# Moving the causal mask of the stick-breaking heads from PE matmuls on the log-weights to a VectorE step on the exponentiated weights

A Trainium2 kernel in raw Bass, reviewed for correctness before it was run.

## The reference

~~~python
import jax, jax.numpy as jnp
from jax import lax
import numpy as np
import jax
import jax.numpy as jnp
D_MODEL = 1024
BATCH = 1
SEQ = 512
DEPTH = 1
CONV_WIDTH = D_MODEL
CONV_K = 3
HEAD_DIM = 64
N_Q_HEADS = 8
N_KV_HEADS = 2
GQA_GROUP = N_Q_HEADS // N_KV_HEADS
WINDOW = 128
BLOCK = WINDOW
ROPE_THETA = 10000.0
Q_WIDTH = N_Q_HEADS * HEAD_DIM
KV_WIDTH = N_KV_HEADS * HEAD_DIM
D_FF = 2816
FFN_CONV_K = 3
EPS = 1e-5
IN_SIZES = (CONV_WIDTH, CONV_WIDTH, CONV_WIDTH, Q_WIDTH, KV_WIDTH, KV_WIDTH, D_MODEL, D_MODEL)
IN_WIDTH = sum(IN_SIZES)
IN_SPLITS = tuple(int(c) for c in np.cumsum(IN_SIZES)[:-1])
def rmsnorm(x, w):
    xf = x.astype(jnp.float32)
    xf = xf * lax.rsqrt(jnp.mean(xf * xf, axis=-1, keepdims=True) + EPS)
    return xf.astype(x.dtype) * w
def causal_dwconv(v, w, b=None):
    k_taps = w.shape[0]
    s = v.shape[1]
    vp = jnp.pad(v, ((0, 0), (k_taps - 1, 0), (0, 0)))
    y = sum(w[i] * vp[:, i:i + s] for i in range(k_taps))
    if b is not None:
        y = y + b
    return y
def rope_tables(positions, dtype):
    inv_freq = ROPE_THETA ** (-jnp.arange(0, HEAD_DIM, 2, dtype=jnp.float32) / HEAD_DIM)
    ang = positions.astype(jnp.float32)[..., None] * inv_freq
    return jnp.cos(ang)[:, :, None, :].astype(dtype), jnp.sin(ang)[:, :, None, :].astype(dtype)
def apply_rope(x, cos, sin):
    x1, x2 = jnp.split(x, 2, axis=-1)
    return jnp.concatenate([x1 * cos - x2 * sin, x2 * cos + x1 * sin], axis=-1)
def sliding_window_attention(q, k, v, sinks):
    b, s = q.shape[:2]
    nb = s // BLOCK
    qb = q.reshape(b, nb, BLOCK, N_KV_HEADS, GQA_GROUP, HEAD_DIM)
    def with_prev(t):
        tb = t.reshape(b, nb, BLOCK, N_KV_HEADS, HEAD_DIM)
        prev = jnp.pad(tb[:, :-1], ((0, 0), (1, 0), (0, 0), (0, 0), (0, 0)))
        return jnp.concatenate([prev, tb], axis=2)
    kk, vv = with_prev(k), with_prev(v)
    scale = HEAD_DIM ** -0.5
    scores = jnp.einsum('bnqhgd,bnkhd->bnhgqk', qb, kk).astype(jnp.float32) * scale
    q_pos = jnp.arange(BLOCK)[:, None] + BLOCK
    k_pos = jnp.arange(2 * BLOCK)[None, :]
    rel = q_pos - k_pos
    band = (rel >= 0) & (rel < WINDOW)
    not_pad = (jnp.arange(nb)[:, None, None] > 0) | (k_pos[None] >= BLOCK)
    valid = band[None] & not_pad
    scores = jnp.where(valid[None, :, None, None], scores, -jnp.inf)
    sink = sinks.astype(jnp.float32).reshape(N_KV_HEADS, GQA_GROUP)[None, None, :, :, None, None]
    m = jnp.maximum(jnp.max(scores, axis=-1, keepdims=True), sink)
    p = jnp.exp(scores - m)
    denom = jnp.sum(p, axis=-1, keepdims=True) + jnp.exp(sink - m)
    probs = (p / denom).astype(v.dtype)
    out = jnp.einsum('bnhgqk,bnkhd->bnqhgd', probs, vv)
    return out.reshape(b, s, Q_WIDTH)
def first_inputs(seed: int = 0) -> dict:
    key = jax.random.key(seed)
    ks = jax.random.split(key, 20)
    f32 = jnp.float32
    def nrm(k, shape, scale):
        return jax.random.normal(k, shape, f32) * scale
    x = jax.random.normal(ks[0], (BATCH, SEQ, D_MODEL), f32)
    positions = jnp.broadcast_to(jnp.arange(SEQ, dtype=jnp.int32), (BATCH, SEQ))
    return {
        "x": x,
        "positions": positions,
        "norm_mix_w": 1.0 + nrm(ks[1], (DEPTH, D_MODEL), 0.02),
        "w_in": nrm(ks[2], (DEPTH, D_MODEL, IN_WIDTH), D_MODEL ** -0.5),
        "b_in": nrm(ks[3], (DEPTH, IN_WIDTH), 0.02),
        "conv_mix_w": nrm(ks[4], (DEPTH, CONV_K, CONV_WIDTH), CONV_K ** -0.5),
        "w_conv_out": nrm(ks[5], (DEPTH, CONV_WIDTH, D_MODEL), CONV_WIDTH ** -0.5),
        "w_attn_out": nrm(ks[6], (DEPTH, Q_WIDTH, D_MODEL), Q_WIDTH ** -0.5),
        "b_attn_out": nrm(ks[7], (DEPTH, D_MODEL), 0.02),
        "sinks": nrm(ks[8], (DEPTH, N_Q_HEADS), 1.0),
        "w_mix_out": nrm(ks[9], (DEPTH, D_MODEL, D_MODEL), D_MODEL ** -0.5),
        "norm_ffn_w": 1.0 + nrm(ks[10], (DEPTH, D_MODEL), 0.02),
        "w_ffn_up": nrm(ks[11], (DEPTH, D_MODEL, 2 * D_FF), D_MODEL ** -0.5),
        "ffn_conv_w": nrm(ks[12], (DEPTH, FFN_CONV_K, D_FF), FFN_CONV_K ** -0.5),
        "ffn_conv_b": nrm(ks[13], (DEPTH, D_FF), 0.02),
        "w_ffn_down": nrm(ks[14], (DEPTH, D_FF, D_MODEL), D_FF ** -0.5),
        "norm_final_w": 1.0 + nrm(ks[15], (D_MODEL,), 0.02),
    }
def first_block(x, positions, norm_mix_w, w_in, b_in, conv_mix_w, w_conv_out, w_attn_out,
              b_attn_out, sinks, w_mix_out, norm_ffn_w, w_ffn_up, ffn_conv_w, ffn_conv_b,
              w_ffn_down, norm_final_w):
    b, s, _ = x.shape
    cos, sin = rope_tables(positions, x.dtype)
    for l in range(DEPTH):
        u = rmsnorm(x, norm_mix_w[l])
        proj = u @ w_in[l] + b_in[l]
        cb, cc, cx, q, k, v, g_conv, g_attn = jnp.split(proj, IN_SPLITS, axis=-1)
        y_conv = (cb * causal_dwconv(cc * cx, conv_mix_w[l])) @ w_conv_out[l]
        q = apply_rope(q.reshape(b, s, N_Q_HEADS, HEAD_DIM), cos, sin)
        k = apply_rope(k.reshape(b, s, N_KV_HEADS, HEAD_DIM), cos, sin)
        v = v.reshape(b, s, N_KV_HEADS, HEAD_DIM)
        y_attn = sliding_window_attention(q, k, v, sinks[l]) @ w_attn_out[l] + b_attn_out[l]
        merged = jax.nn.sigmoid(g_conv) * y_conv + jax.nn.sigmoid(g_attn) * y_attn
        x = x + merged @ w_mix_out[l]
        u = rmsnorm(x, norm_ffn_w[l])
        up, gate = jnp.split(u @ w_ffn_up[l], 2, axis=-1)
        a = causal_dwconv(up, ffn_conv_w[l], ffn_conv_b[l])
        x = x + (jax.nn.silu(a) * gate) @ w_ffn_down[l]
    return rmsnorm(x, norm_final_w)
N_SB_HEADS = 8
N_FOX_HEADS = 8
SB_WIDTH = N_SB_HEADS * HEAD_DIM
FOX_WIDTH = N_FOX_HEADS * HEAD_DIM
MIX_WIDTH = SB_WIDTH + FOX_WIDTH
IN_WIDTH_2 = 3 * SB_WIDTH + 3 * FOX_WIDTH + N_FOX_HEADS
BLOCK_Q = 128
N_MOD = 9
EPS_2 = 1e-6
def rms_norm(x, gain):
    xf = x.astype(jnp.float32)
    y = xf * lax.rsqrt(jnp.mean(xf * xf, axis=-1, keepdims=True) + EPS_2)
    return (y * gain.astype(jnp.float32)).astype(x.dtype)
def modulate(h, shift, scale):
    return h * (1 + scale[:, None, :]) + shift[:, None, :]
def swiglu(h, w_gate, w_up, w_down):
    return (jax.nn.silu(h @ w_gate) * (h @ w_up)) @ w_down
def split_heads(t, n_heads):
    b, s, _ = t.shape
    return t.reshape(b, s, n_heads, HEAD_DIM).transpose(0, 2, 1, 3)
def stick_breaking_attention(q, k, v):
    seq = q.shape[2]
    scale = HEAD_DIM ** -0.5
    outs = []
    for start in range(0, seq, BLOCK_Q):
        end = start + BLOCK_Q
        z = jnp.einsum('bhqd,bhkd->bhqk', q[:, :, start:end], k[:, :, :end]).astype(jnp.float32) * scale
        mask = jnp.arange(end)[None, :] < jnp.arange(start, end)[:, None]
        log_beta = jax.nn.log_sigmoid(z)
        log_keep = jnp.where(mask, jax.nn.log_sigmoid(-z), 0.0)
        later = lax.cumsum(log_keep, axis=3, reverse=True) - log_keep
        w = jnp.where(mask, jnp.exp(log_beta + later), 0.0)
        outs.append(jnp.einsum('bhqk,bhkd->bhqd', w.astype(v.dtype), v[:, :, :end]))
    return jnp.concatenate(outs, axis=2)
def forgetting_attention(q, k, v, log_f_cum):
    seq = q.shape[2]
    scale = HEAD_DIM ** -0.5
    outs = []
    for start in range(0, seq, BLOCK_Q):
        end = start + BLOCK_Q
        z = jnp.einsum('bhqd,bhkd->bhqk', q[:, :, start:end], k[:, :, :end]).astype(jnp.float32) * scale
        z = z + log_f_cum[:, :, start:end, None] - log_f_cum[:, :, None, :end]
        mask = jnp.arange(end)[None, :] <= jnp.arange(start, end)[:, None]
        p = jax.nn.softmax(jnp.where(mask, z, -jnp.inf), axis=-1)
        outs.append(jnp.einsum('bhqk,bhkd->bhqd', p.astype(v.dtype), v[:, :, :end]))
    return jnp.concatenate(outs, axis=2)
def hybrid_mixer(h, w_in, b_f, g_q, g_k, w_o):
    proj = h @ w_in
    splits = [SB_WIDTH, 2 * SB_WIDTH, 3 * SB_WIDTH,
              3 * SB_WIDTH + FOX_WIDTH, 3 * SB_WIDTH + 2 * FOX_WIDTH, 3 * SB_WIDTH + 3 * FOX_WIDTH]
    sb_q, sb_k, sb_v, fox_q, fox_k, fox_v, fox_f = jnp.split(proj, splits, axis=-1)
    sb_out = stick_breaking_attention(split_heads(sb_q, N_SB_HEADS), split_heads(sb_k, N_SB_HEADS),
                                      split_heads(sb_v, N_SB_HEADS))
    fq = rms_norm(split_heads(fox_q, N_FOX_HEADS), g_q[None, :, None, :])
    fk = rms_norm(split_heads(fox_k, N_FOX_HEADS), g_k[None, :, None, :])
    log_f = jax.nn.log_sigmoid((fox_f + b_f).astype(jnp.float32))
    log_f_cum = jnp.cumsum(log_f, axis=1).transpose(0, 2, 1)
    fox_out = forgetting_attention(fq, fk, split_heads(fox_v, N_FOX_HEADS), log_f_cum)
    heads = jnp.concatenate([sb_out, fox_out], axis=1)
    b, _, s, _ = heads.shape
    return heads.transpose(0, 2, 1, 3).reshape(b, s, MIX_WIDTH) @ w_o
def second_inputs(seed: int = 0) -> dict:
    key = jax.random.key(seed)
    ks = jax.random.split(key, 20)
    nrm = jax.random.normal
    d_s = D_MODEL ** -0.5
    return {
        'x': nrm(ks[0], (BATCH, SEQ, D_MODEL), jnp.float32),
        'c': nrm(ks[1], (BATCH, D_MODEL), jnp.float32),
        'w_mod': nrm(ks[2], (DEPTH, D_MODEL, N_MOD * D_MODEL), jnp.float32) * (0.1 * d_s),
        'b_mod': nrm(ks[3], (DEPTH, N_MOD * D_MODEL), jnp.float32) * 0.01,
        'g_ffn1': 1.0 + 0.02 * nrm(ks[4], (DEPTH, D_MODEL), jnp.float32),
        'w1_gate': nrm(ks[5], (DEPTH, D_MODEL, D_FF), jnp.float32) * d_s,
        'w1_up': nrm(ks[6], (DEPTH, D_MODEL, D_FF), jnp.float32) * d_s,
        'w1_down': nrm(ks[7], (DEPTH, D_FF, D_MODEL), jnp.float32) * D_FF ** -0.5,
        'g_mix': 1.0 + 0.02 * nrm(ks[8], (DEPTH, D_MODEL), jnp.float32),
        'w_in': nrm(ks[9], (DEPTH, D_MODEL, IN_WIDTH_2), jnp.float32) * d_s,
        'b_f': jax.random.uniform(ks[10], (DEPTH, N_FOX_HEADS), jnp.float32, 1.0, 4.0),
        'g_q': 1.0 + 0.02 * nrm(ks[11], (DEPTH, N_FOX_HEADS, HEAD_DIM), jnp.float32),
        'g_k': 1.0 + 0.02 * nrm(ks[12], (DEPTH, N_FOX_HEADS, HEAD_DIM), jnp.float32),
        'w_o': nrm(ks[13], (DEPTH, MIX_WIDTH, D_MODEL), jnp.float32) * MIX_WIDTH ** -0.5,
        'g_ffn2': 1.0 + 0.02 * nrm(ks[14], (DEPTH, D_MODEL), jnp.float32),
        'w2_gate': nrm(ks[15], (DEPTH, D_MODEL, D_FF), jnp.float32) * d_s,
        'w2_up': nrm(ks[16], (DEPTH, D_MODEL, D_FF), jnp.float32) * d_s,
        'w2_down': nrm(ks[17], (DEPTH, D_FF, D_MODEL), jnp.float32) * D_FF ** -0.5,
    }
def second_block(x, c, w_mod, b_mod, g_ffn1, w1_gate, w1_up, w1_down, g_mix, w_in, b_f, g_q, g_k,
              w_o, g_ffn2, w2_gate, w2_up, w2_down):
    c_act = jax.nn.silu(c)
    for l in range(DEPTH):
        mod = c_act @ w_mod[l] + b_mod[l]
        sh1, sc1, ga1, sh2, sc2, ga2, sh3, sc3, ga3 = jnp.split(mod, N_MOD, axis=-1)
        h = modulate(rms_norm(x, g_ffn1[l]), sh1, sc1)
        x = x + 0.5 * (1 + ga1[:, None, :]) * swiglu(h, w1_gate[l], w1_up[l], w1_down[l])
        h = modulate(rms_norm(x, g_mix[l]), sh2, sc2)
        x = x + (1 + ga2[:, None, :]) * hybrid_mixer(h, w_in[l], b_f[l], g_q[l], g_k[l], w_o[l])
        h = modulate(rms_norm(x, g_ffn2[l]), sh3, sc3)
        x = x + 0.5 * (1 + ga3[:, None, :]) * swiglu(h, w2_gate[l], w2_up[l], w2_down[l])
    return x
def setup_inputs(seed=0):
    out = dict(first_inputs(seed))
    for name, value in second_inputs(seed + 1).items():
        if name != "x":
            out[name + "_2"] = value
    return out
def reference(
    x, positions, norm_mix_w, w_in, b_in, conv_mix_w, w_conv_out, w_attn_out, b_attn_out, sinks,
    w_mix_out, norm_ffn_w, w_ffn_up, ffn_conv_w, ffn_conv_b, w_ffn_down, norm_final_w, c_2,
    w_mod_2, b_mod_2, g_ffn1_2, w1_gate_2, w1_up_2, w1_down_2, g_mix_2, w_in_2, b_f_2, g_q_2,
    g_k_2, w_o_2, g_ffn2_2, w2_gate_2, w2_up_2, w2_down_2,
):
    x = first_block(
        x, positions, norm_mix_w, w_in, b_in, conv_mix_w, w_conv_out, w_attn_out, b_attn_out,
        sinks, w_mix_out, norm_ffn_w, w_ffn_up, ffn_conv_w, ffn_conv_b, w_ffn_down,
        norm_final_w,
    )
    return second_block(
        x, c_2, w_mod_2, b_mod_2, g_ffn1_2, w1_gate_2, w1_up_2, w1_down_2, g_mix_2, w_in_2,
        b_f_2, g_q_2, g_k_2, w_o_2, g_ffn2_2, w2_gate_2, w2_up_2, w2_down_2,
    )
_drawn_inputs = setup_inputs
def setup_inputs(seed=0):
    import zlib
    import numpy as np
    out = dict(_drawn_inputs(seed))
    spreads = {}
    factors = {'b_attn_out': 4.341,
     'sinks': 5.548,
     'norm_ffn_w': 3.777,
     'ffn_conv_b': 5.4,
     'b_mod_2': 3.639,
     'g_ffn1_2': 6.342,
     'g_mix_2': 4.565,
     'g_q_2': 8.0,
     'g_k_2': 8.0,
     'g_ffn2_2': 7.942}
    for name, (base, spread) in spreads.items():
        noise = np.random.default_rng([zlib.crc32(name.encode()), seed]).standard_normal(out[name].shape)
        drawn = base * np.exp(spread * noise) if base else spread * noise
        out[name] = jnp.asarray(drawn.astype(out[name].dtype))
    for name, factor in factors.items():
        out[name] = (out[name] * factor).astype(out[name].dtype)
    return out
~~~

## The kernel before

This version passed the check below.

Parts that the change does not touch are left out, as marked.

~~~python
from contextlib import ExitStack
import numpy as np
import concourse.bass as bass
from concourse import mybir
from concourse.alu_op_type import AluOpType as ALU
ACT = mybir.ActivationFunctionType
F32 = mybir.dt.float32
F32R = mybir.dt.float32r
I32 = mybir.dt.int32
AX_X = mybir.AxisListType.X
P = 128
SEQ = 512
TB = SEQ // P
D_MODEL = 1024
KC = D_MODEL // P
HEAD_DIM = 64
D_FF = 2816
FF_TILES = D_FF // P
FF_PARTS = (8, 8, 6)
N_SWA_HEADS = 8
IN1 = dict(cb=0, cc=1024, cx=2048, q=3072, k=3584, v=3712, gc=3840, ga=4864)
IN2 = dict(sq=0, sk=512, sv=1024, fq=1536, fk=2048, fv=2560, ff=3072)
N_FOX = 8
N_MOD = 9
MOD_TILES = N_MOD * KC
MOD_CHUNKS = N_MOD * KC
MOD_RING = 5
MOD_GROUPS = ((0, 20), (20, 32), (32, 52), (52, 72))
MOD_BANKS = [(t1 - t0) // 4 for t0, t1 in MOD_GROUPS]
EPS1 = 1e-5
EPS2 = 1e-6
MASKED = -1e30
ROPE_THETA = 10000.0
TWO_PI = 6.283185307179586
PI_A = 6.28125
PI_B = float(np.float32(TWO_PI - PI_A))
ROUND = 12582912.0
SCALE = HEAD_DIM ** -0.5
SLOTS = 4
LN_EXP = "natural_log_exp_and_others"
TRI_BANK = (0, 1, 2, 2)
TRI_COL = (0, 0, 0, 256)
TRI_OFF = (0, 512, 896, 1152)
TRI_N = (512, 384, 256, 128)
TRI = 1280
PACKED = ((0, 0, 512), (1, 512, 384), (2, 896, 384))
ATT_BANKS = ((2, 3, 4), (5, 6, 7))
N_STEPS = 8
N_SB = 4
HEAD_ORDER = (0, 1, 2, 3, 6, 4, 5, 7)
OPEN_STRIPS = 3
AUX = 7
LATE_BANK = ATT_BANKS[(N_STEPS - 1) % 2][1]
O_BANK = 7
W_N = 2 * P
VEC_TILES = (
# ... lines 57 to 60 left out
VEC = {}
# ... lines 62 to 66 left out
VEC_ROWS = [sum(n for _, n in tile) for tile in VEC_TILES]
N_VEC = sum(len(tile) for tile in VEC_TILES)
C_IDENT, C_FREQ, C_ROT, C_DUP, C_TRIU, C_TRIN, C_HEADS, C_LE, C_GT = 0, 128, 192, 320, 576, 704, 832, 960, 1088
N_FIRST = C_FREQ + 1
C_PICK = C_GT + P
N_CONST = C_PICK + 16
HALF = SEQ // 2
TURN_BANKS = 5
UNITS = []
U = {}
# ... lines 77 to 79 left out
QKV = (4, 5, 0, 1, 2, 3)
# ... lines 81 to 97 left out
N_UNITS = len(UNITS)
THIRD = [U[n] + 2 for n in ((0, "up", 0), (1, "up", 0), "gate_f", (2, "up", 0))]
MOD_AT = {}
# ... lines 101 to 104 left out
FILL = {"mix": 0, "ffn0": 1, "ffn1": 2, "mix2": 3, "heads": 4, "ffn2": 5}
N_SQ, N_SUM, N_NORM = KC + 1, KC - 1, KC + 1
SQ = {"ffn0": 0, "ffn1": 1, "mix2": 2, "ffn2": 3}
Y_FILL = {"conv": 0, "merge": 8}
# ... lines 109 to 111 left out
def constants():
# ... lines 113 to 127 left out
    return c
def slot_banks(i, n):
    return ATT_BANKS[(i + n) % 2]
def staged(i):
# ... lines 132 to 136 left out
def two_blocks(nc, d, out):
    ctx = ExitStack()
    with ctx:
        def sb(name, shape, dt=F32, stack=ctx):
            return stack.enter_context(nc.sbuf_tensor(name, shape, dt))
        def sem(name):
            return ctx.enter_context(nc.semaphore(name))
# ... lines 144 to 221 left out
        ps = ctx.enter_context(nc.psum_tensor("ps", [P, 8, SEQ], F32))
# ... lines 223 to 225 left out
        HEADS = [slice(HEAD_DIM * n, HEAD_DIM * (n + 1)) for n in range(2)]
# ... lines 227 to 270 left out
        def strip(u):
            name, c, k0, n_k = UNITS[u]
            w = d[name] if len(d[name].shape) == 2 else d[name][0]
            return w.rearrange("(k p) n -> p k n", p=P)[:, k0:k0 + n_k, c:c + P]
        def tri(banks, j):
            return ps[:, banks[TRI_BANK[j]], TRI_COL[j]:TRI_COL[j] + TRI_N[j]]
        def packed(banks):
            return [(banks[b], at, n) for b, at, n in PACKED]
        EPS_COL = {EPS1: small[:, 0:1], EPS2: small[:, 1:2], EPS1 * EPS2: small[:, 2:3]}
# ... lines 280 to 285 left out
        GAIN = {"mix": lambda c: vcol("norm_mix_w", c), "ffn0": lambda c: vcol("norm_ffn_w", c)}
        SHIFT = {"mix": None, "ffn0": None}
# ... lines 288 to 290 left out
        EPS_OF = {"mix": EPS1, "ffn0": EPS1, "ffn1": EPS1 * EPS2, "mix2": EPS2, "ffn2": EPS2}
# ... lines 292 to 309 left out
        def sync(e):
# ... lines 311 to 313 left out
            def load_strip(u):
                e.dma_start(w_raw[u % SLOTS][:, 0:UNITS[u][3], :], strip(u)).then_inc(raw_in[u % SLOTS], 16)
            e.dma_start(consts[:, 0:N_FIRST], d["consts"][:, 0:N_FIRST]).then_inc(first_in, 16)
            load_x(0)
            load_x(1)
# ... lines 319 to 322 left out
            load_strip(2)
            e.dma_start(consts[:, C_ROT:N_CONST], d["consts"][:, C_ROT:N_CONST]).then_inc(const_in, 16)
            load_strip(3)
            for t in range(1, len(VEC_TILES)):
# ... lines 327 to 341 left out
        def scalar(e):
            own = [0]
            def after_own(ins):
                ins.then_inc(act_own, 1)
                own[0] += 1
                e.wait_ge(act_own, own[0])
            cut = [0]
            def cut_hi(u):
# ... lines 350 to 424 left out
            for n, c in enumerate(QKV):
# ... lines 426 to 430 left out
                dst = q1[:, c, :] if c < 4 else (k1[:, 0, :] if c == 4 else v_t)
                e.activation(dst, ubank(u), ACT.Identity, bias=vcol("b_in", IN1["q"] // P + c)).then_inc(bank_read[u % 2], 1)
                if n < 4:
                    for v in (2 * n, 2 * n + 1):
# ... lines 435 to 556 left out
            NF = TB * N_FOX
# ... lines 558 to 582 left out
            def sb_weights(i, n):
                e.wait_ge(sb_later, 2 * i + n + 1)
                for b, at, w in packed(slot_banks(i, n)):
                    e.activation(att[n][:, at:at + w], ps[:, b, 0:w], ACT.Exp).then_inc(sb_exped, 1)
            def fox_exp(i, n):
                c0 = 4 + 16 * n
# ... lines 589 to 595 left out
            def fox_cut(i, n):
                e.wait_ge(fx_turned, 2 * (i - N_SB) + n + 1)
                for b, at, w in packed(slot_banks(i, n)):
                    e.activation(p_hi[n][:, at:at + w], ps[:, b, 0:w], ACT.Copy).then_inc(pt_hi, 1)
            def square_q(t):
# ... lines 601 to 606 left out
            def roots(i, t):
                e.wait_ge(head_total, 2 * t + 2)
                for c in range(2):
                    ins = e.activation(t_b[c][:, :], bank(slot_banks(i, 0)[1 + c]), ACT.Ln, bias=EPS_COL[EPS2], scale=1.0 / HEAD_DIM)
                after_own(ins)
                for c in range(2):
# ... lines 613 to 645 left out
            for i in range(N_SB):
# ... lines 647 to 671 left out
                e.wait_ge(at_valued, 2 * i + 2)
                e.activation(heads[:, i, :], bank(slot_banks(i, 0)[0]), ACT.Copy).then_inc(at_out, 1)
                stage_v(i + 1)
            for i in range(N_SB, N_STEPS):
# ... lines 676 to 685 left out
                if last:
                    fox_cut(i, 1)
                    cut_hi(u + 3)
                    e.wait_ge(at_valued, 2 * i + 2)
                    e.activation(u_hi[:, i, :], bank(slot_banks(i, 0)[0]), ACT.Copy).then_inc(u_hi_set, 1)
                    break
                square_q(t)
# ... lines 693 to 703 left out
                if i + 2 == N_STEPS:
                    e.activation(u_hi[:, i, :], bank(slot_banks(i, 0)[0]), ACT.Copy).then_inc(u_hi_set, 1)
                else:
                    e.activation(heads[:, i, :], bank(slot_banks(i, 0)[0]), ACT.Copy).then_inc(at_out, 1)
                stage_v(i + 1)
                if i + 2 == N_STEPS:
# ... lines 710 to 715 left out
            for c in range(KC + 1):
                if c < KC:
                    cut_hi(u0 + c + 2)
                if c:
                    dst = out_sb[:, c - 1, :]
                    e.wait_ge(out_turned, c)
                    e.activation(dst, bank(2 + (c - 1) % 4), ACT.Copy).then_inc(out_copied, 1)
        def vector(e):
            own = [0]
            def after_own(ins):
                ins.then_inc(dve_own, 1)
                own[0] += 1
                e.wait_ge(dve_own, own[0])
            cut = [0]
            def cut_lo(u):
# ... lines 731 to 754 left out
            def norm(which, first_unit):
                f = FILL[which]
                n0 = SQ[which] * N_NORM
                def low(c, cols=slice(0, SEQ), ready=None):
                    if ready is None:
                        e.wait_ge(u_hi_set, f * KC + c + 1)
                    else:
                        e.wait_ge(*ready)
                    dst, src, hi = u_lo[:, c, cols], t_b[c % 2][:, cols], f32(u_hi[:, c, cols])
                    if SHIFT[which] is None:
                        return e.tensor_tensor(dst, src, hi, ALU.subtract)
                    return e.scalar_tensor_tensor(out=dst, in0=src, scalar=SHIFT[which](c), in1=hi, op0=ALU.add, op1=ALU.subtract)
                def scaled(c, cols=slice(0, SEQ)):
                    e.scalar_tensor_tensor(out=t_b[c % 2][:, cols], in0=x[:, c, cols], scalar=GAIN[which](c), in1=rstd[:, cols],
# ... lines 769 to 783 left out
            def residual(u0, gain=None, which=None):
                for c in range(KC):
# ... lines 786 to 791 left out
                    for cols in halves:
                        if gain is None:
                            ins = e.tensor_tensor(x[:, c, cols], x[:, c, cols], ubank(u)[:, cols], ALU.add)
                        else:
                            ins = e.scalar_tensor_tensor(out=x[:, c, cols], in0=ubank(u)[:, cols], scalar=gain(c), in1=x[:, c, cols], op0=ALU.mult, op1=ALU.add)
                        ins.then_inc(bank_read[u % 2] if cols is halves[-1] else x_half, 1)
                    if which == "ffn1" and 0 <= c - 2 < MOD_BANKS[0]:
                        mod_sum(0, c - 2)
# ... lines 800 to 840 left out
            def mod_chunk(m):
# ... lines 842 to 846 left out
                else:
                    e.wait_ge(mod_taken, m)
                    e.scalar_tensor_tensor(out=acc, in0=r, scalar=c_act[:, k:k + 1], in1=acc, op0=ALU.mult, op1=ALU.add).then_inc(mod_taken, 1)
            def conv(dst, src, w_col, last_sem, bias=None):
                if bias is None:
                    after_own(e.tensor_scalar(dst, src[:, 2:2 + SEQ], w_col(2), None, ALU.mult))
                else:
                    after_own(e.tensor_scalar(dst, src[:, 2:2 + SEQ], w_col(2), bias, ALU.mult, ALU.add))
                after_own(e.scalar_tensor_tensor(out=dst, in0=src[:, 1:1 + SEQ], scalar=w_col(1), in1=dst, op0=ALU.mult, op1=ALU.add))
                e.scalar_tensor_tensor(out=dst, in0=src[:, 0:SEQ], scalar=w_col(0), in1=dst, op0=ALU.mult, op1=ALU.add).then_inc(last_sem, 1)
            e.wait_ge(pool_set, 1)
            e.tensor_copy(ones_r[:, :], ones[:, :])
            for at in (0, P):
                ins = e.tensor_copy(mask_win[:, at:at + P], ones[:, :])
            ins.then_inc(warm_set, 1)
            e.wait_ge(vec_turned, 1)
# ... lines 863 to 887 left out
            e.wait_ge(pool_set, 6)
            e.tensor_copy(ident_r[:, :], ident)
            e.tensor_copy(mask_win[:, 0:P], consts[:, C_LE:C_LE + P])
            e.tensor_copy(mask_win[:, P:2 * P], consts[:, C_GT:C_GT + P])
            e.tensor_scalar(mask_first[:, 0:P], ones[:, :], MASKED, None, ALU.mult)
            e.tensor_copy(mask_first[:, P:2 * P], consts[:, C_GT:C_GT + P])
            e.tensor_copy(tri_neg[:, :], consts[:, C_TRIN:C_TRIN + P])
            e.tensor_scalar(ones_neg[:, :], ones[:, :], -1.0, None, ALU.mult).then_inc(const_set, 1)
            e.wait_ge(first_in, 16)
            e.wait_ge(pos_landed, 16)
            after_own(e.tensor_copy(ang, pos32.bitcast(I32)))
            after_own(e.tensor_scalar(ang, ang, consts[:, C_FREQ:C_FREQ + 1], None, ALU.mult))
            for table, turn, add in ((sin_t, 0.0, 0.0), (cos_t, 0.25, TWO_PI / 4)):
                after_own(e.tensor_scalar(rnd, ang, 1.0 / TWO_PI, turn, ALU.mult, ALU.add))
# ... lines 902 to 905 left out
                if add:
                    after_own(e.tensor_scalar(table, table, add, None, ALU.add))
                e.tensor_scalar(table, table, 3.141592, -3.141592, ALU.min, ALU.max).then_inc(angle_set, 1)
            def rope(n):
                dst = q1[:, n - 1, :] if n else k1[:, 0, :]
                e.wait_ge(rotated, n + 1)
                e.wait_ge(tables_set, 2)
                e.tensor_tensor(t_b[0][:, :], bank(4 + n % 2), sin_t, ALU.mult)
                after_own(e.tensor_tensor(t_b[1][:, :], dst, cos_t, ALU.mult))
                e.tensor_tensor(dst, t_b[0][:, :], t_b[1][:, :], ALU.add).then_inc(roped, 1)
                e.wait_ge(roped, n + 1)
            for n in range(6):
# ... lines 918 to 921 left out
            def stage_heads(n, q_src, k_src, v_src):
# ... lines 923 to 925 left out
                e.tensor_tensor(k_lo2, k_src, f32(k_hi2), ALU.subtract).then_inc(q_lo_set, 1)
                if v_src is not None:
                    stage_values(n, v_src)
            def stage_values(n, v_src):
# ... lines 930 to 1012 left out
            residual(U["mix_out"], None, "ffn0")
            def ffn(f, gain=None, last=None, final=False):
                for part, tiles in enumerate(FF_PARTS):
                    u0 = U[f, "up", part]
# ... lines 1017 to 1038 left out
                            if t == 0:
                                e.wait_ge(plain_root, 1)
                            e.scalar_tensor_tensor(out=x[:, t, :], in0=x[:, t, :], scalar=vcol("norm_final_w", t), in1=plain_r,
                                                   op0=ALU.mult, op1=ALU.mult).then_inc(x_final, 1)
                        if f == 1 and part == 1 and t <= MOD_BANKS[3]:
                            if t < MOD_BANKS[3]:
                                mod_sum(3, t)
                            else:
                                mod_finish(3)
                    residual(U[f, "down", part], gain, last if part == 2 else None)
            norm("ffn0", U[0, "up", 0])
            w_col = VEC["norm_final_w"]
            after_own(e.tensor_tensor(w2e[:, :], vec[:, w_col:w_col + KC], vec[:, w_col:w_col + KC], ALU.mult))
            after_own(e.tensor_scalar(w2e[:, :], w2e[:, :], EPS2, None, ALU.add))
            e.tensor_scalar(w2_last[:, :], ones[:, :], w2e[:, KC - 1:KC], None, ALU.mult).then_inc(w2_set, 1)
            ffn(0, None, "ffn1")
            mod_finish(0)
            norm("ffn1", U[1, "up", 0])
            for k in range(MOD_BANKS[1]):
                mod_sum(1, k)
            mod_finish(1)
            ffn(1, lambda c: factor(0, c), "mix2")
            norm("mix2", U["gate_f"])
            p0 = U["proj"]
            NF = TB * N_FOX
            fa, fe, fl = (gate[:, n * NF:(n + 1) * NF] for n in range(3))
            def stage_q(q_src, n0):
                e.wait_ge(st_q_hi, n0 + 1)
                return e.scalar_tensor_tensor(out=q_lo2, in0=q_src, scalar=SCALE, in1=f32(q_hi2), op0=ALU.mult, op1=ALU.subtract)
            def stage_k(k_src, n0):
                e.wait_ge(st_q_hi, n0 + 1)
                return e.tensor_tensor(k_lo2, k_src, f32(k_hi2), ALU.subtract)
            def stage_v(i):
                u = p0 + 3 * i + 2
                e.wait_ge(st_v_hi, 2 * i + 2)
                for h in range(2):
                    cols = slice(HEAD_DIM * h, HEAD_DIM * (h + 1))
                    ins = e.tensor_tensor(v_lo[:, :, h, cols], ubank(u).rearrange("p (t n) -> p t n", n=P)[:, :, cols], f32(v_hi[:, :, h, cols]), ALU.subtract)
                ins.then_inc(bank_read[u % 2], 1)
            def sb_keep(i, n):
                e.wait_ge(sb_soft, 2 * i + n + 1)
                for b, at, w in packed(slot_banks(i, n)):
                    ins = e.scalar_tensor_tensor(out=att[n][:, at:at + w], in0=ps[:, b, 0:w], scalar=0.0, in1=att[n][:, at:at + w], op0=ALU.max, op1=ALU.add)
                ins.then_inc(sb_kept, 1)
            def sb_cut(n, ready, n0):
                first = own[0]
                for k in range(4):
                    if k < 3:
                        _, at, w = PACKED[k]
                        e.wait_ge(ready, n0 + k + 1)
                        e.tensor_copy(p_hi[n][:, at:at + w], att[n][:, at:at + w]).then_inc(dve_own, 1)
                        own[0] += 1
                    if k:
                        _, at, w = PACKED[k - 1]
                        e.wait_ge(dve_own, first + k)
                        e.tensor_tensor(p_lo[n][:, at:at + w], att[n][:, at:at + w], f32(p_hi[n][:, at:at + w]), ALU.subtract).then_inc(p_cut, 1)
            def fox_peak(i, n):
                c0 = 4 + 16 * n
                mx, nm = small[:, c0:c0 + 4], small[:, c0 + 4:c0 + 8]
                forget = f_wide[:, :, 2 * (i - N_SB) + n]
                e.wait_ge(at_scored, 2 * i + n + 1)
                for b in range(TB):
                    ins = e.tensor_reduce(mx[:, b:b + 1], tri(slot_banks(i, n), TB - 1 - b), AX_X, ALU.max)
                after_own(ins)
                after_own(e.tensor_tensor(mx, mx, forget, ALU.add))
                e.tensor_tensor(nm, forget, mx, ALU.subtract).then_inc(fx_peak, 1)
            def fox_divide(i, n):
                den = small[:, 12 + 16 * n:16 + 16 * n]
                e.wait_ge(fx_exped, 2 * (i - N_SB) + n + 1)
                after_own(e.reciprocal(den, den))
                for b in range(TB):
                    j = TB - 1 - b
                    w = att[n][:, TRI_OFF[j]:TRI_OFF[j] + TRI_N[j]]
                    ins = e.tensor_scalar(w, w, den[:, b:b + 1], None, ALU.mult)
                ins.then_inc(fx_prob, 1)
            def fox_cut(i, n):
                for k, (b, at, w) in enumerate(packed(slot_banks(i, n))):
                    e.wait_ge(pt_hi, 6 * (i - N_SB) + 3 * n + k + 1)
                    e.tensor_tensor(p_lo[n][:, at:at + w], ps[:, b, 0:w], f32(p_hi[n][:, at:at + w]), ALU.subtract).then_inc(p_cut, 1)
            def take_k(i):
                u = p0 + 3 * i + 1
                e.wait_ge(unit_done, u + 1)
                e.tensor_copy(fk[:, :], ubank(u)).then_inc(bank_read[u % 2], 1)
            def normalise(t):
                for c, (dst, g) in enumerate(((fq, "g_q_2"), (fk, "g_k_2"))):
                    e.wait_ge(head_root, 2 * t + c + 1)
                    e.scalar_tensor_tensor(out=dst[:, :], in0=dst[:, :], scalar=vcol(g, t), in1=t_b[c][:, :],
                                           op0=ALU.mult, op1=ALU.mult).then_inc(head_normed, 1)
            def stage_normed(i):
                n0 = staged(i - 1)
                stage_q(fq[:, :], n0).then_inc(st_q_lo, 1)
                stage_k(fk[:, :], n0 + 1).then_inc(st_q_lo, 1)
            def fill_head(pos):
                c = HEAD_ORDER[pos]
                e.wait_ge(u_hi_set, FILL["heads"] * KC + pos + 1)
                e.tensor_tensor(u_lo[:, c, :], heads[:, c, :], f32(u_hi[:, c, :]), ALU.subtract).then_inc(u_lo_set, 1)
            cut_lo(p0 + 2)
            stage_q(ubank(p0), 0).then_inc(bank_read[p0 % 2], 1)
            cut_lo(p0 + 3)
            stage_k(ubank(p0 + 1), 1).then_inc(bank_read[(p0 + 1) % 2], 1)
# ... lines 1139 to 1141 left out
            e.wait_ge(f_log, 1)
            e.scalar_tensor_tensor(out=fl, in0=fa, scalar=0.0, in1=fe, op0=ALU.min, op1=ALU.subtract).then_inc(f_exp, 1)
            cut_lo(p0 + 4)
            e.wait_ge(fc_summed, 1)
# ... lines 1146 to 1149 left out
            for i in range(N_SB):
# ... lines 1151 to 1161 left out
                else:
                    stage_k(ubank(u + 1), staged(i) + 1).then_inc(bank_read[(u + 1) % 2], 1)
                sb_cut(0, sb_exped, 6 * i)
                cut_lo(u + 3)
                sb_cut(1, sb_exped, 6 * i + 3)
                cut_lo(u + 4)
                if last:
# ... lines 1169 to 1171 left out
            for i in range(N_SB, N_STEPS):
# ... lines 1173 to 1181 left out
                if last:
                    fox_cut(i, 1)
                    cut_lo(u + 3)
                    e.wait_ge(u_hi_set, FILL["heads"] * KC + KC)
                    e.tensor_tensor(u_lo[:, i, :], bank(slot_banks(i, 0)[0]), f32(u_hi[:, i, :]), ALU.subtract).then_inc(u_lo_set, 1)
                    break
                cut_lo(u + 3)
# ... lines 1189 to 1193 left out
                if i + 2 == N_STEPS:
                    for pos in range(4):
                        fill_head(pos)
                    e.wait_ge(u_hi_set, FILL["heads"] * KC + 5)
                    e.tensor_tensor(u_lo[:, i, :], bank(slot_banks(i, 0)[0]), f32(u_hi[:, i, :]), ALU.subtract).then_inc(u_lo_set, 1)
                stage_v(i + 1)
                if i + 2 == N_STEPS:
# ... lines 1201 to 1205 left out
        def gpsimd(e):
# ... lines 1207 to 1219 left out
            for t in range(N_STEPS - N_SB):
                e.tensor_copy(pick[:, t, :], consts[:, C_PICK + t:C_PICK + t + 1].broadcast_to([P, P])).then_inc(pool_set, 1)
            for m in range(2 * N_SB):
                a = att[m % 2]
                e.wait_ge(sb_kept, m + 1)
                for j in range(TB):
                    blk = a[:, TRI_OFF[j]:TRI_OFF[j] + P]
                    ins = e.affine_select(out=blk, in_=blk, compare_op=ALU.is_gt, fill=0.0, base=0, pattern=[[1, P]], channel_multiplier=-1)
                    if j != 2:
                        ins.then_inc(sb_masked, 1)
# ... lines 1230 to 1242 left out
        def tensor(e):
            def mm(out_, lhsT, rhs, start, stop=True, skip=False):
                return e.matmul(out_, lhsT, rhs, start=start, stop=stop, skip_group_check=skip)
            def turn(out_, in_, n=P):
                return e.transpose(out_, in_, consts[0:n, C_IDENT:C_IDENT + n])
            def three(out_, left, right, start, stop, skip=False):
                mm(out_, left[0], right[0], start, skip, skip=skip and not start)
                mm(out_, left[0], right[1], False, skip, skip=skip)
                return mm(out_, left[1], right[0], False, stop or skip, skip=skip)
            def unit(u, acts, ready=None):
                n_k = UNITS[u][3]
                c = u % SLOTS
# ... lines 1255 to 1259 left out
                for k in range(n_k):
                    if ready:
                        e.wait_ge(ready[0], ready[1] + k + 1)
                    ins = three(ubank(u), (w_hi[c][:, k, :], w_lo[c][:, k, :]), (acts[0][:, k, :], acts[1][:, k, :]), k == 0, k == n_k - 1)
                ins.then_inc(unit_done, 1)
            def keep_busy(n, b=2):
                for _ in range(n):
                    mm(ps[:, b, 0:2 * P], ones_r[:, :], mask_win[:, :], True, True)
            def unit_pair(u, acts, ready):
                for v in (u, u + 1):
                    e.wait_ge(lo_cut, v + 1)
                    if v >= 2:
                        e.wait_ge(bank_read[v % 2], v // 2)
                for k in range(KC):
                    e.wait_ge(u_hi_set, ready + k + 1)
                    for v in (u, u + 1):
                        c = v % SLOTS
                        mm(ubank(v), w_hi[c][:, k, :], acts[0][:, k, :], k == 0, False)
                        mm(ubank(v), w_lo[c][:, k, :], acts[0][:, k, :], False, False)
                    e.wait_ge(u_lo_set, ready + k + 1)
                    for v in (u, u + 1):
                        ins = mm(ubank(v), w_hi[v % SLOTS][:, k, :], acts[1][:, k, :], False, k == KC - 1)
                        if k == KC - 1:
                            ins.then_inc(unit_done, 1)
            u_act, y_act, o_act = (u_hi, u_lo), (y_hi, y_lo), (o_hi, o_lo)
            def total(which, sums=ssum, last=ones):
                e.wait_ge(summed, (SQ[which] + 1) * N_SUM)
                for h in range(2):
                    mm(total_bank(h), ones[:, :], sums[:, half(h)], True, False)
                for h in range(2):
                    e.wait_ge(squared, SQ[which] * N_SQ + KC + h)
                    mm(total_bank(h), last[:, :], t_b[1][:, half(h)], False, True).then_inc(total_done, 1)
            def turn_half(tb, c):
                n = tb // 2 * KC + c
# ... lines 1294 to 1344 left out
            def rotate(n):
                dst = q1[:, n - 1, :] if n else k1[:, 0, :]
                u = U["qkv"] + (n + 1 if n else 0)
                e.wait_ge(bank_read[u % 2], u // 2 + 1)
                if n == 0:
                    e.wait_ge(const_in, 16)
                if n >= 2:
                    e.wait_ge(roped, n - 1)
                mm(bank(4 + n % 2), consts[:, C_ROT:C_ROT + P], dst, True, True).then_inc(rotated, 1)
            def turn_x(c):
                for v in (2 * c, 2 * c + 1):
# ... lines 1356 to 1378 left out
            for kv in range(2):
                mm(bank(2 + kv), consts[:, C_DUP + kv * P:C_DUP + (kv + 1) * P], k1[:, 0, :], True, True).then_inc(k_copied, 1)
            rotate(4)
            def both(outs, left, right, start=False):
                for n in range(2):
                    ins = mm(outs[n], left[n], right[n], start, True, skip=True)
                return ins
            def three_of_both(outs, left, right, start=False):
                both(outs, left[0], right[0], start)
                both(outs, left[0], right[1])
# ... lines 1389 to 1391 left out
            def win_scores(r):
# ... lines 1393 to 1399 left out
                for h in range(2):
                    for b in range(TB):
                        mm(regs[b][h], ident_r[:, :], (mask_win if b else mask_first)[:, :], b % 2 == 0, True, skip=True)
                for b in range(TB):
                    bs, ks = slice(b * P, (b + 1) * P), slice(max(b - 1, 0) * P, (b + 1) * P)
                    own = regs[b] if b else [reg[:, P:W_N] for reg in regs[b]]
                    ins = three_of_both(own, (of_heads(q_hi2, bs), of_heads(q_lo2, bs)), (of_heads(k_hi2, ks), of_heads(k_lo2, ks)))
                ins.then_inc(w_scored, 1)
            def win_turn(n):
                e.wait_ge(w_prob, n + 1)
                for j in range(TB):
                    for b in range(j, min(j + 2, TB)):
                        src = att_a[:, b * W_N + (0 if b > j else P):b * W_N + (P if b > j else W_N)]
                        at = (j % 2) * W_N + (b - j) * P
                        ins = turn(ps[:, 2 + 2 * (n % 2) + j // 2, at:at + P], src)
                ins.then_inc(w_turned, 1)
            def win_values(n, r, h):
# ... lines 1417 to 1420 left out
                for j in range(TB):
                    w = min(2, TB - j) * P
                    at = j * W_N
                    ins = three(ps[:, O_BANK, j * P:j * P + w], (v_hi[:, j, h, :], v_lo[:, j, h, :]), (w_p_hi[:, at:at + w], w_p_lo[:, at:at + w]),
                                h == 0 and j == 0, True, skip=True)
                ins.then_inc(w_valued, 1)
            e.wait_ge(const_set, 1)
# ... lines 1428 to 1471 left out
                    ins = turn(ps[:, 2 + k, ((t - t0) % 4) * P:((t - t0) % 4 + 1) * P], mod_acc[:, t, :])
                    if (t - t0) % 4 == 3:
                        ins.then_inc(mod_turned, 1)
            total("ffn0")
            keep_busy(18)
            ffn(0)
            e.wait_ge(summed_b, KC - 1)
            e.wait_ge(w2_set, 1)
            total("ffn1", ssum_b, w2_last)
            mm(bank(5), ones[:, :], ssum[:, :], True, False)
            mm(bank(5), ones[:, :], t_b[1][:, :], False, True).then_inc(plain_total, 1)
            mod_turn(1)
            ffn(1)
            total("mix2")
            keep_busy(18)
            p0 = U["proj"]
            u = U["gate_f"]
            NF = TB * N_FOX
            fl = gate[:, 2 * NF:3 * NF]
            def project_v(i):
                e.wait_ge(proj_v, i + 1)
                for tb in range(TB):
                    ins = turn(ps[:, (p0 + 3 * i + 2) % 2, tb * P:(tb + 1) * P], v_t[:, tb * P:(tb + 1) * P])
                ins.then_inc(pv_turned, 1)
            def sb_scores(i):
                for j in (1, 2, 3, 0):
                    js, qs = slice(j * P, (j + 1) * P), slice(j * P, SEQ)
                    if j == 0:
                        second_head_free(i)
                    ins = three_of_both([tri(slot_banks(i, n), j) for n in range(2)], (of_heads(k_hi2, js), of_heads(k_lo2, js)),
                                        (of_heads(q_hi2, qs), of_heads(q_lo2, qs)), j < 3)
                ins.then_inc(at_scored, 2)
            def second_head_free(i):
                if i == 0:
                    e.wait_ge(nf_set, 1)
                elif i + 1 == N_STEPS:
                    e.wait_ge(u_lo_set, FILL["heads"] * KC + 5)
                else:
                    e.wait_ge(at_out, i)
            def sb_suffix(i, n):
                for t in range(TB):
                    e.wait_ge(p_cut, cuts_before(i) + 3 * n + TRI_BANK[t] + 1)
                    for j in range(t + 1):
                        dst = tri(slot_banks(i, n), j)[:, (t - j) * P:]
                        for pp in (p_hi[n], p_lo[n]):
                            mm(dst, (tri_neg if t == j else ones_neg)[:, :], pp[:, TRI_OFF[t]:TRI_OFF[t] + TRI_N[t]], False, skip=True)
                for j in range(TB):
                    ins = mm(tri(slot_banks(i, n), j)[:, 0:P], ident_r[:, :], mask_win[:, 0:P], False, skip=True)
                ins.then_inc(sb_later, 1)
            def fox_scores(i):
                e.wait_ge(aux_set, 3)
                e.wait_ge(pool_set, 15)
                for b in (2, 1, 0, 3):
                    bs, ks = slice(b * P, (b + 1) * P), slice(0, (b + 1) * P)
                    if b == 3:
                        second_head_free(i)
                    regs = [tri(slot_banks(i, n), TB - 1 - b) for n in range(2)]
                    three_of_both(regs, (of_heads(q_hi2, bs), of_heads(q_lo2, bs)), (of_heads(k_hi2, ks), of_heads(k_lo2, ks)), b > 0)
                    both(regs, of_heads(pick[:, i - N_SB, :], slice(0, P)), of_heads(gates, ks))
                for n in range(2):
                    for b in reversed(range(TB)):
                        reg = tri(slot_banks(i, n), TB - 1 - b)
                        ins = mm(reg[:, b * P:(b + 1) * P], ident_r[:, :], mask_win[:, P:2 * P], False, True, skip=True)
                    ins.then_inc(at_scored, 1)
            def fox_turn(i, n):
                e.wait_ge(fx_prob, 2 * (i - N_SB) + n + 1)
                for j in range(TB):
                    for b in range(j, TB):
                        at = TRI_OFF[TB - 1 - b] + j * P
                        ins = turn(tri(slot_banks(i, n), j)[:, (b - j) * P:(b - j + 1) * P], att[n][:, at:at + P])
                ins.then_inc(fx_turned, 1)
            def tri_values(i, n):
                u_v = p0 + 3 * i + 2
                e.wait_ge(bank_read[u_v % 2], u_v // 2 + 1)
                for j in range(TB):
                    e.wait_ge(p_cut, cuts_before(i) + (6 if i < N_SB else 0) + 3 * n + TRI_BANK[j] + 1)
                    at = slice(TRI_OFF[j], TRI_OFF[j] + TRI_N[j])
                    ins = three(ps[:, slot_banks(i, 0)[0], j * P:SEQ], (v_hi[:, j, n, :], v_lo[:, j, n, :]), (p_hi[n][:, at], p_lo[n][:, at]),
                                n == 0 and j == 0, True, skip=True)
                ins.then_inc(at_valued, 1)
            def head_totals(i, t):
                if i < N_SB:
                    e.wait_ge(sb_exped, 6 * i + 3)
                else:
                    e.wait_ge(p_cut, cuts_before(i) + 3)
                for c in range(2):
                    e.wait_ge(head_sq, 2 * t + c + 1)
                    mm(bank(slot_banks(i, 0)[1 + c]), consts[:, C_HEADS:C_HEADS + P], t_b[c][:, :], True, True).then_inc(head_total, 1)
            def open_strip(c):
                u = U["w_o"] + c
                e.wait_ge(lo_cut, u + 1)
                if c < 2:
                    e.wait_ge(bank_read[u % 2], u // 2)
# ... lines 1565 to 1578 left out
            for tb in range(TB):
                dst = ps[:, 6, tb * N_FOX:(tb + 1) * N_FOX]
                for t in range(tb + 1):
                    ins = mm(dst, consts[:, C_TRIU:C_TRIU + P] if t == tb else ones[:, :], fl[:, t * N_FOX:(t + 1) * N_FOX], t == 0, t == tb)
            ins.then_inc(fc_summed, 1)
            project_v(0)
# ... lines 1585 to 1647 left out
NAMES = ("x", "positions", "norm_mix_w", "w_in", "b_in", "conv_mix_w", "w_conv_out", "w_attn_out", "b_attn_out",
# ... lines 1649 to 1651 left out
def kernel(**inputs):
    import concourse.bacc as bacc
    from concourse.bass_utils import run_bass_kernel_spmd
    nc = bacc.Bacc("TRN2", target_bir_lowering=False, num_devices=1)
    arrays = {name: np.ascontiguousarray(inputs[name]) for name in NAMES} | {"consts": constants()}
    arrays = {"in_" + n: a for n, a in arrays.items()}
    d = {n[3:]: nc.dram_tensor(n, a.shape, mybir.dt.from_np(a.dtype), kind="ExternalInput").ap() for n, a in arrays.items()}
    out = nc.dram_tensor("out", (1, SEQ, D_MODEL), F32, kind="ExternalOutput").ap()
# ... lines 1660 to 1662 left out
~~~

## The change

The stick-breaking heads masked their diagonal blocks by adding a large negative constant to the PSUM logits with four identity matmuls per head. This version drops those matmuls from `sb_suffix`. Instead, `sb_cut` takes `min(-C_GT, w)` on each 128x128 diagonal block after the exponential. `-C_GT` is huge above the diagonal and zero elsewhere, so allowed weights stay and forbidden ones become zero, at the cost of a few short VectorE instructions and less PE work.

~~~diff
--- before.py
+++ after.py
@@ -1080,18 +1080,25 @@
                 for b, at, w in packed(slot_banks(i, n)):
                     ins = e.scalar_tensor_tensor(out=att[n][:, at:at + w], in0=ps[:, b, 0:w], scalar=0.0, in1=att[n][:, at:at + w], op0=ALU.max, op1=ALU.add)
                 ins.then_inc(sb_kept, 1)
             def sb_cut(n, ready, n0):
-                first = own[0]
+                copied = []
                 for k in range(4):
                     if k < 3:
                         _, at, w = PACKED[k]
                         e.wait_ge(ready, n0 + k + 1)
+                        if ready is sb_exped:
+                            for j in range(TB):
+                                if TRI_BANK[j] == k:
+                                    blk = att[n][:, TRI_OFF[j]:TRI_OFF[j] + P]
+                                    ins = e.scalar_tensor_tensor(out=blk, in0=consts[:, C_GT:C_GT + P], scalar=-1.0, in1=blk, op0=ALU.mult, op1=ALU.min)
+                            after_own(ins)
                         e.tensor_copy(p_hi[n][:, at:at + w], att[n][:, at:at + w]).then_inc(dve_own, 1)
                         own[0] += 1
+                        copied.append(own[0])
                     if k:
                         _, at, w = PACKED[k - 1]
-                        e.wait_ge(dve_own, first + k)
+                        e.wait_ge(dve_own, copied[k - 1])
                         e.tensor_tensor(p_lo[n][:, at:at + w], att[n][:, at:at + w], f32(p_hi[n][:, at:at + w]), ALU.subtract).then_inc(p_cut, 1)
             def fox_peak(i, n):
                 c0 = 4 + 16 * n
                 mx, nm = small[:, c0:c0 + 4], small[:, c0 + 4:c0 + 8]
@@ -1513,11 +1520,9 @@
                     e.wait_ge(p_cut, cuts_before(i) + 3 * n + TRI_BANK[t] + 1)
                     for j in range(t + 1):
                         dst = tri(slot_banks(i, n), j)[:, (t - j) * P:]
                         for pp in (p_hi[n], p_lo[n]):
-                            mm(dst, (tri_neg if t == j else ones_neg)[:, :], pp[:, TRI_OFF[t]:TRI_OFF[t] + TRI_N[t]], False, skip=True)
-                for j in range(TB):
-                    ins = mm(tri(slot_banks(i, n), j)[:, 0:P], ident_r[:, :], mask_win[:, 0:P], False, skip=True)
+                            ins = mm(dst, (tri_neg if t == j else ones_neg)[:, :], pp[:, TRI_OFF[t]:TRI_OFF[t] + TRI_N[t]], False, skip=True)
                 ins.then_inc(sb_later, 1)
             def fox_scores(i):
                 e.wait_ge(aux_set, 3)
                 e.wait_ge(pool_set, 15)
~~~

## The check

The check is the build for the chip, then a run in the instruction-level simulator with its race detector on. The run must end, and the outputs must be finite and agree with the reference within bounds. The ways it can end:

A. it passes
B. a data race: two accesses to the same memory (SBUF, PSUM or DRAM) that nothing orders, a PSUM bank conflict among them
C. a semaphore race: a wait that different increments can meet, or an increment or clear that is not ordered with a wait and can change what the wait sees
D. deadlock or hang: instructions wait on each other for ever, whether the build finds the cycle, the simulator stops, or the run times out
E. NaN or inf turns up in an output or on the way
F. wrong values: finite, but they differ from the reference by more than the check allows
G. a read of memory that was never written or still holds another tile's data, or an access out of bounds
H. the build refuses the kernel: no space, an operand or instruction that the hardware rules do not allow, or a check of the builder such as low-precision accumulation
I. the chip stops the program with an error

## The review, before the run

**Mask algebra.** The blocks are laid out [key partition, query free], and a weight is valid when query > key. `C_GT` is copied straight into `mask_win[:, P:2 * P]` and added to scores as a causal mask. It therefore holds -1e30 where free > partition and 0 elsewhere. `min(-1 * C_GT, w)` gives w where query > key and (minus) zero where query <= key. This is the required strict mask, and it matches the `affine_select` on the keep side.

**Block selection.** `TRI_BANK` is (0, 1, 2, 2), so k=0 masks j=0, k=1 masks j=1, and k=2 masks j=2 and j=3 at offsets 896 and 1152. All four diagonal blocks are covered, and each lies inside `PACKED[k]`. `ready is sb_exped` leaves the keep-side call alone.

**Order on VectorE.** The mask runs after `e.wait_ge(ready, n0 + k + 1)`, so ScalarE has finished that piece. The Trainium skill's VectorE page says that a same-engine read-after-write needs a semaphore. `after_own(ins)` supplies it before `tensor_copy`. For k=2 the increment sits on the second of two in-order instructions, as in `sb_keep`.

**Counts.** In the `sb_exped` call each k below 3 now adds two to `dve_own`. The old `first + k` would be wrong, but `copied[k - 1]` records the actual value after each copy. `p_cut` still rises three times per call, so the PE waits hold. `sb_later` still rises once per head, on the last suffix matmul (t=3, j=3, low part).

**PSUM.** The removed matmuls only accumulated onto regions that the score matmuls had already written, and `stop` defaults to True on the remaining ones. No bank changes hands earlier than before, because `sb_later` still follows all PE writes.

**consts.** VectorE already read `C_GT` in setup, and no line shown rewrites it. Both inputs start at partition 0.

**Numerics before the mask.** This place deserves the least trust. `sb_weights` runs `ACT.Exp` on PSUM, and the forbidden entries now reach it unmasked. For query <= key in a diagonal block, every later key in that block is also forbidden. The keep terms there were set to zero by `affine_select(... fill=0.0 ...)`, so the suffix subtracts nothing. The exponential sees the bare score z, not a log-weight bounded by zero. Previously it saw about -1e30 and gave 0.

The size of z follows from the inputs:
- `g_mix_2` is multiplied by 4.565, the normalised rows have unit rms, and `1 + sc2` is about 1 ± 0.07.
- With `w_in_2` scaled by 1/32, q and k entries have a standard deviation of about 4.6.
- z = q·k/8 over 64 dimensions then has a standard deviation of about 4.6² · 8 / 8 ≈ 21.

fp32 exp overflows above 88.7, which is about 4.2 standard deviations. A normal tail there is about 1.2e-5. The product of two random vectors has a somewhat heavier tail, giving about 2e-5.

The forbidden diagonal entries number 8 heads × 4 blocks × 8256 ≈ 264,000, so roughly 3 to 6 should overflow. At least one `+inf` written to `att[n]` is nearly certain. The softplus path, with its max(z, 0) term in `sb_keep`, does not exponentiate large positive scores. This is a new exposure.

After the overflow, `min(-0.0, inf)` is 0. No NaN forms, and p_hi, p_lo and the output would be correct. The result therefore turns on whether the simulator rejects a non-finite value on the way. A finiteness check on instruction results stops at the Exp in `sb_weights`; a check on outputs alone would let it through.

Chances: A 0.26, B 0.02, C 0.01, D 0.01, E 0.66, F 0.02, G 0.01, H 0.01, I 0.00.

Forecast: E

## The result

The version produced NaN or inf.

~~~text
NonfiniteError: dt.float32@ps_set+2048:[[4096, 128], [1, 384]]_acted has 1 nonfinite elements, 0.002034505208333333%
~~~

## Why

**The fault.** The change deletes this loop from `sb_suffix`:

`for j in range(TB):`
`    ins = mm(tri(slot_banks(i, n), j)[:, 0:P], ident_r[:, :], mask_win[:, 0:P], False, skip=True)`

The loop added a large negative number to every forbidden entry (query <= key) of the four diagonal blocks before the exponential. The new mask in `sb_cut` runs only after `e.wait_ge(ready, n0 + k + 1)` on `sb_exped`. In between, `sb_weights` still runs `e.activation(att[n][:, at:at + w], ps[:, b, 0:w], ACT.Exp)` over whole pieces, forbidden entries included.

**What the exponential receives.** An allowed entry is the score z minus the softplus terms of its own and later keys, so it is at most about zero. For a forbidden entry, its own keep term and those of later keys in the block are zero, through `affine_select(... fill=0.0 ...)`. Nothing is subtracted, and bare z is exponentiated.

`g_mix_2` is scaled by 4.565 and the stick-breaking q and k get no norm of their own, so z has a standard deviation near 21. fp32 exp overflows above about 88.7. Over some 264,000 forbidden entries, a few overflows are expected.

**The message.** The partition step 4096 equals 8 * 512, so the pattern counts fp32 elements. Offset 2048 is then bank 4. A width of 384 in bank 4 is the third `PACKED` piece of banks (2, 3, 4), which holds blocks j=2 and j=3 for a head with i + n even. One bad element in 128 * 384 = 49152 is 0.0020345%, as printed. About 16,512 of these entries are forbidden, so a single overflow is plausible. `_acted` reads as the result of an activation on that operand. The simulator stopped there, before `sb_cut` could mask that piece.

**Repair (not run).** Put the two deleted lines back before `ins.then_inc(sb_later, 1)`. Forbidden entries then sit near -1e30 and exp gives 0. This removes the infinity itself, so it is a cure. No counts change, because `sb_later` still rises once per head. The new `scalar_tensor_tensor` in `sb_cut` becomes redundant and can go together with its `after_own(ins)`, which leaves the same instructions as the earlier version, the one that passed. A bound on the logits before Exp would also keep the later mask usable, at the cost of extra work (not run).

The `copied` list keeps the `dve_own` waits right, and the `after_own(ins)` call makes `tensor_copy` wait for the masked blocks. They have nothing to do with the infinity.

**Not settled.** Which head and step it was: bank 4 fits several. The suffix `_acted` is interpreted, not documented. Some activation lines and `constants()` are left out. `fox_cut` also reads such a piece, but with Copy and after unchanged arithmetic. Whether the final values would have agreed is not shown.

## On a chip

Probably no harm, but nothing shown proves it: by ordinary arithmetic, `min` of zero and +inf is zero, so the infinity would be discarded before `p_hi` and `p_lo` are cut. The Trainium skill's ScalarE activation-table page says large inputs take a high-saturation cubic, but gives neither the value exp returns there nor VectorE's rule for `min` with inf or NaN.

## The review in hindsight

The review was right. The deciding step was asking what the forbidden entries hold at the exponential once the mask moved behind it: "The exponential sees the bare score z, not a log-weight bounded by zero." It then put a number on z from the input factors (standard deviation about 21, limit 88.7, 3 to 6 overflows) instead of stopping at the correct mask algebra.

It also named the place, "stops at the Exp in `sb_weights`". The operand in the message fits: a 384-wide piece of bank 4. It saw that `min` would have hidden the infinity from the outputs, and left open only whether intermediate results are checked. The run shows that this activation result was.

## What to carry to other kernels

When a mask moves from before an exponential to after it, work out what the masked entries now hold at the exponential. A bound that holds for the kept entries, such as a log-weight below zero, need not hold for the masked ones. Size the masked entries from the input scales against fp32's exp limit of about 88.7, over the number of entries. A later `min` or select that would discard the infinity does not help when the simulator rejects a non-finite activation result as it is made.
